# A change to a kernel

A Trainium2 kernel in raw Bass. Each change is traced through the code before it is run; then its result is given, and at the end why.

## The inputs

From the reference program:

~~~python
D_MODEL = 1024
BATCH = 1
SEQ = 512
DEPTH = 2
MEM_LEN = 256
N_MIXERS = 3
HEAD_DIM = 64
N_MIX_HEADS = 12
MIX_WIDTH = N_MIX_HEADS * HEAD_DIM
N_MEM_HEADS = 4
MEM_WIDTH = N_MEM_HEADS * HEAD_DIM
OUT_WIDTH = MIX_WIDTH + MEM_WIDTH
Q_BLOCK = 128
MLA_Q_RANK = 256
MLA_KV_RANK = 128
MLA_NOPE_DIM = 64
MLA_ROPE_DIM = 32
MLA_QK_DIM = MLA_NOPE_DIM + MLA_ROPE_DIM
MLA_V_DIM = 64
ROPE_THETA = 10000.0
MOBA_BLOCK = 256
MOBA_TOPK = 3
D_FF = 2816
CONV_WIDTH = 3
EPS = 1e-6
POS_OFFSET_MAX = 1024
FOX_IN = 3 * MIX_WIDTH + N_MIX_HEADS + MEM_WIDTH
MLA_IN = MLA_Q_RANK + MLA_KV_RANK + MLA_ROPE_DIM + MEM_WIDTH
MOBA_IN = 3 * MIX_WIDTH + MEM_WIDTH
DEPTH_2 = 1
ATTN_WIDTH = D_MODEL // 2
N_Q_HEADS = ATTN_WIDTH // HEAD_DIM
N_KV_HEADS = N_Q_HEADS // 4
Q_PER_KV = N_Q_HEADS // N_KV_HEADS
WINDOW = 128
BLOCK = 128
CONV_CH = D_MODEL // 4
CONV_WIDTH_2 = 31
MEM_WIDTH_2 = D_MODEL // 4
N_MEM_HEADS_2 = MEM_WIDTH_2 // HEAD_DIM
MIX_WIDTH_2 = ATTN_WIDTH + CONV_CH + MEM_WIDTH_2
def setup_inputs(seed=0):
    out = dict(first_inputs(seed))
    for name, value in second_inputs(seed + 1).items():
        if name != "x":
            out[name + "_2"] = value
    return out
def setup_inputs(seed=0):
    import zlib
    import numpy as np
    out = dict(_drawn_inputs(seed))
    spreads = {}
    factors = {'mem_norm': 8.0,
     'mem_q_gain': 8.0,
     'mem_k_gain': 8.0,
     'fox_q_gain': 4.802,
     'fox_k_gain': 4.248,
     'mla_qa_norm': 8.0,
     'mla_kva_norm': 5.012,
     'mla_q_gain': 8.0,
     'mla_k_gain': 8.0,
     'ffn_conv_b': 5.217,
     'g_ffn1_2': 3.58,
     'g_mix_2': 3.976,
     'g_q_2': 8.0,
     'g_k_2': 8.0,
     'sinks_2': 200.0,
     'b_dw_2': 33.816,
     'g_conv_ln_2': 30.685,
     'b_conv_ln_2': 64.0,
     'g_mem_2': 8.0,
     'g_mq_2': 8.0,
     'g_mk_2': 8.0,
     'g_ffn2_2': 3.858}
    for name, (base, spread) in spreads.items():
        noise = np.random.default_rng([zlib.crc32(name.encode()), seed]).standard_normal(out[name].shape)
        drawn = base * np.exp(spread * noise) if base else spread * noise
        out[name] = jnp.asarray(drawn.astype(out[name].dtype))
    for name, factor in factors.items():
        out[name] = (out[name] * factor).astype(out[name].dtype)
    return out
~~~

## The kernel

This version passes the check below. Parts that the changes do not touch are left out, as marked.

~~~python
from contextlib import ExitStack
import numpy as np
from concourse import mybir
F32 = mybir.dt.float32
F32R = mybir.dt.float32r
BF16 = mybir.dt.bfloat16
I32 = mybir.dt.int32
ALU = mybir.AluOpType
ACT = mybir.ActivationFunctionType
AX = mybir.AxisListType.X
T = 512
MEM = 256
# ... lines 13 to 38 left out
def out_parts(first, late):
    return ([(2 * c, first, late) for c in range(OPEN)]
            + [x for c in range(OPEN) for x in ((2 * c, late, 8), (2 * c + 1, first, 8))])
# ... lines 42 to 44 left out
def weight_plan():
# ... lines 46 to 49 left out
    def ffn(gate, up, down, layer, off, mixed=True):
        for s in range(2):
            for p in range(HALF):
                c = 128 * (HALF * s + p)
                if mixed and (s, p) == (0, 0):
                    at = [0, 0]
                    for x, n in FIRST:
                        out((gate, up)[x], layer, (0, off)[x], n, 128 * at[x])
                        at[x] += n
                    continue
# ... lines 60 to 63 left out
    def wide(name, layer, cols, rows=8):
        for k in range(rows):
            for c in cols:
                t.append(None if c is None else (name, layer, 128 * k, c))
# ... lines 68 to 80 left out
            mem("w_mem_kv_2")
        else:
            wide("fox", 0, fox_cols(what, p))
    opened("w_out", 0, OUT_ORDER, rows(0, 4) + out_parts(4, 7))
    ffn("ffn_w_up", "ffn_w_up", "ffn_w_down", 0, FF)
    wide("mla", 0, LAT_COLS)
    wide("mla", 0, (0, 128))
    for g in range(3):
        wide("mla_q", 0, up_cols("mla_q", g), 2)
        wide("mla_kv", 0, up_cols("mla_kv", g), 1)
        if g:
            opened("w_out", 1, OUT_ORDER, rows(0, 2) if g == 1 else rows(2, 5) + out_parts(5, 7))
    ffn("ffn_w_up", "ffn_w_up", "ffn_w_down", 1, FF)
    ffn("w_ffn1_gate_2", "w_ffn1_up_2", "w_ffn1_down_2", 0, 0, False)
    for what, c in BLK_GROUPS:
        if what == "row":
            out("w_in_2", 0, 128 * c)
        else:
            wide("w_in_2", 0, (c, c + 128))
    opened("w_out_2", 0, BLK_ORDER, rows(0, 2) + rows(2, 4) + out_parts(4, 7))
    ffn("w_ffn2_gate_2", "w_ffn2_up_2", "w_ffn2_down_2", 0, 0)
    return t
PARAMS = [("mix0", 8), ("mix1", 8), ("nf0", 8), ("nf1", 8), ("memn", 8), ("f1", 8), ("mix2", 8), ("memn2", 8),
          ("f2", 8), ("mq0", 1), ("mq1", 1), ("foxq", 1), ("gq2", 1), ("gmq2", 1), ("mlaq", 1),
          ("mk0", 1), ("mk1", 1), ("foxk", 1), ("gk2", 1), ("gmk2", 1), ("mlak", 1), ("qa", 2), ("kva", 1),
          ("bf", 12), ("db", 2), ("lg", 2), ("lb", 2), ("sink", 8), ("fr", 24), ("gr", 32),
          ("dw", 62), ("cw0", 132), ("cb0", 44), ("cw1", 132), ("cb1", 44)]
def param_plan():
    at, n = {}, 0
    for name, k in PARAMS:
        at[name] = n
        n += k
    return at, n
WARM = {("pbcast", (0, 1)): 9, ("pscore", (0, 2, 0)): 13,
        ("pscore", (1, 0, 0)): 5, ("pscore", (1, 0, 1)): 10, ("pturn", (1, 0, 0, 0)): 14, ("pscore", (2, 0, 0)): 12}
# ... lines 116 to 122 stand in the diff
        if self.time[-1]:
            self.phases.append(([], []))
            self.time.append(0.0)
        self.phases[-1][0].append((sem, value))
    def takes(self, t):
        self.time[-1] += t
    def raises(self, sem, n):
        self.phases[-1][1].append((sem, n, self.time[-1]))
def size_of(x, cols=1):
    n = 1
# ... lines 133 to 141 stand in the diff
            yield s
    def wait_ge(self, sem, value):
        self.parts[-1].waits_for(sem, value)
    def then_inc(self, sem, n):
        self.parts[-1].raises(sem, n)
        return self
    def took(self, t):
        self.parts[-1].takes(t)
        return self
    def matmul(self, out, a, b, start, stop):
        rows, cols, n = a.shape[0], size_of(a), size_of(b)
        form = (rows > 64, cols > 64)
        t = 0.2 if self.array not in (None, form) else 0.0
        self.array = form
        if b.dtype == F32:
            own = 2 * max(0.109, n / 1200)
        else:
            own = max(n / 2400 + 0.013, 0.109 if b.dtype == F32R else 0.057)
        return self.took(t + (own / 2 if rows == 64 or out.shape[0] == 64 else own))
    def transpose(self, out, a, b):
        t = 0.2 if self.array not in (None, (True, True)) else 0.0
        self.array = (True, True)
        return self.took(t + 0.109)
    def tensor_tensor(self, out, a, b, op):
        n = size_of(out)
        return self.took(0.1 + n / 450 if self.name == "pool" else 0.064 + n / 960)
    def tensor_copy(self, out, a):
        return self.took(0.1 + size_of(out) / 650 if self.name == "pool" else 0.064 + size_of(out) / 960)
    def scalar_tensor_tensor(self, out, a, x, b, op0, op1):
        return self.took(0.12 + size_of(out) / 960)
    def tensor_scalar(self, out, a, x, y, op0, op1=None):
        return self.took(0.12 + size_of(out) / 960)
    def tensor_reduce(self, out, a, axis, op, negate=False):
# ... lines 175 to 184 stand in the diff
        return self.took(0.47)
LANDING = {"pe": 0.23, "dve": 0.17, "act": 0.19, "pool": 0.2, "sp": 3.0}
class Arranged:
    def __init__(self, trials, free, reach, chains):
        self.trials, self.free, self.reach = trials, free, reach
        raised = {}
        self.first, self.node = {}, []
        for e, t in trials.items():
            t.parts = t.parts[:1] + [p for p in t.parts[1:] if p.does()]
            for i, p in enumerate(t.parts):
                self.first[e, i] = len(self.node)
                for f in range(len(p.phases)):
                    self.node.append((e, i, f))
        self.level = {}
        for x, (e, i, f) in enumerate(self.node):
            for sem, n, t in trials[e].parts[i].phases[f][1]:
                self.level[sem] = self.level.get(sem, 0) + n
                raised.setdefault(sem, []).append((self.level[sem], x, t))
        self.after = [[] for _ in self.node]
        self.due = [[] for _ in self.node]
        for x, (e, i, f) in enumerate(self.node):
            if f:
                self.due[x].append((x - 1, None))
            for sem, value in trials[e].parts[i].phases[f][0]:
                y = next(z for z in raised[sem] if z[0] >= value)
                if y[1] != x:
                    self.due[x].append((y[1], y[2]))
        for e, t in trials.items():
            prev = {}
            for i, p in enumerate(t.parts):
                for c in chains(e, p) if e in free else [0]:
                    if c in prev:
# ... lines 217 to 222 stand in the diff
        self.rank()
        self.order = {e: [] for e in trials}
        self.run()
    def took(self, x):
        e, i, f = self.node[x]
        return self.trials[e].parts[i].time[f]
    def rank(self):
        left = [len(d) for d in self.due]
        order, open_ = [], [x for x, n in enumerate(left) if not n]
        while open_:
            x = open_.pop()
            order.append(x)
            for y in self.after[x]:
                left[y] -= 1
                if not left[y]:
                    open_.append(y)
        assert len(order) == len(self.node)
        self.far = [0.0] * len(self.node)
        for x in reversed(order):
            self.far[x] = self.took(x) + LANDING[self.node[x][0]] + max((self.far[y] for y in self.after[x]), default=0.0)
    def run(self):
        end, begun = [None] * len(self.node), [0.0] * len(self.node)
        engines = list(self.trials)
        clock = {e: 0.0 for e in engines}
        todo = {e: list(range(len(self.trials[e].parts))) for e in engines}
        at = {e: None for e in engines}
        def open_at(x):
            t = 0.0
            for y, lag in self.due[x]:
                if end[y] is None:
                    return None
                same = self.node[y][0] == self.node[x][0]
                if lag is None or lag < 0:
                    t = max(t, end[y])
                else:
                    t = max(t, begun[y] + lag + LANDING[self.node[y][0]])
            return t
        def blocked(e, i):
            x = self.first[e, i]
            return any(end[y] is None and self.node[y][0] == e and self.node[y][1] != i
                       for z in range(x, x + len(self.trials[e].parts[i].phases)) for y, lag in self.due[z])
        while any(todo.values()) or any(x is not None for x in at.values()):
            best = None
            for e in engines:
                if at[e] is not None:
                    t = open_at(at[e])
                    if t is not None:
                        t = max(t, clock[e])
                        if best is None or t < best[0]:
                            best = (t, 0.0, e, at[e], None)
                    continue
                reach = self.reach if e in self.free else 1
                found = None
                for i in todo[e][:reach]:
                    t = open_at(self.first[e, i])
                    if t is None or blocked(e, i):
                        continue
                    t = max(t, clock[e])
                    z = (t, -self.far[self.first[e, i]], e, self.first[e, i], i)
                    if found is None or z[:2] < found[:2]:
# ... lines 283 to 292 stand in the diff
                todo[e].remove(i)
                self.order[e].append(i)
            begun[x], end[x] = t, t + self.took(x)
            clock[e] = end[x]
            part = self.trials[e].parts[self.node[x][1]]
            at[e] = x + 1 if self.node[x][2] + 1 < len(part.phases) else None
        self.end = max(clock.values())
    def steps(self, e):
        return [self.trials[e].parts[i].step for i in self.order[e][1:]]
class Signals:
    def __init__(self, nc, ctx, clock):
        self.nc, self.ctx, self.sems, self.count, self.value = nc, ctx, {}, {}, {}
        self.clock, self.when = clock, {}
    def mark(self, name, key, sem=None):
        sem = sem or name
        if sem not in self.sems:
            self.sems[sem] = self.ctx.enter_context(self.nc.semaphore("s_" + sem.replace(".", "_")))
            self.count[sem] = 0
        self.count[sem] += 1
        self.value[name, key] = (self.sems[sem], self.count[sem])
        self.when[name, key] = self.clock[0]
    def __call__(self, name, key):
        return self.value[name, key]
    def sem(self, name):
        return self.sems[name]
class Once:
    def __init__(self, eng):
        self.eng, self.seen = eng, {}
    def wait_ge(self, sem, value):
        if self.seen.get(sem, 0) < value:
            self.seen[sem] = value
            self.eng.wait_ge(sem, value)
class Local:
    def __init__(self, sem):
        self.sem, self.n = sem, 0
# ... lines 328 to 330 left out
class Slots:
    def __init__(self, n, need):
        self.n, self.at, self.of, self.before, self.need = n, -1, {}, {}, need
        self.freed = [[] for _ in range(n)]
    def take(self, key, freed, slot=None):
        if slot is None:
            self.at = (self.at + 1) % self.n
            slot = self.at
        free = None
        while free is not self.freed[slot]:
# ... lines 341 to 345 left out
class Step:
    def __init__(self, kind, key, a):
        self.kind, self.key, self.a = kind, key, a
RAISES = {
# ... lines 350 to 357 left out
    "evac": ("evac.act",),
# ... lines 359 to 387 left out
    "gsilu": ("gated.silu",),
    "gmul": ("gated.mul",),
    "gated": ("gated.act", "gated.dve"),
    "silu": ("silu.act",),
# ... lines 392 to 414 left out
def program(nc, io):
    with ExitStack() as ctx:
# ... lines 417 to 420 left out
        PA, NPAR = param_plan()
# ... lines 422 to 505 left out
        PSA = ctx.enter_context(nc.psum_tensor("PSA", [128, 8, T], F32))
# ... lines 507 to 514 left out
        now = [0.0]
        done = Signals(nc, ctx, now)
# ... lines 517 to 528 left out
        def after(n, f):
            order[0] += 1
            pend.append((now[0] + n, order[0], f))
# ... lines 532 to 537 left out
        def settle():
            while pend and min(y[0] for y in pend) <= now[0]:
# ... lines 540 to 544 left out
        def side_step():
# ... lines 546 to 548 left out
            if cost is None:
                side.pop(0)
                return 0.0
            now[0] += cost
            settle()
            return cost
        def beat(n):
            now[0] += n
# ... lines 557 to 563 left out
        def idle():
            if not side or not side_step():
                now[0] += 1
                settle()
            assert now[0] < 1e5
# ... lines 569 to 571 left out
        def ready(tokens, lag=3):
            return all(t in done.value and done.when.get(t, 0) <= now[0] - lag for t in tokens)
# ... lines 574 to 576 left out
        def need(tokens):
            for t in tokens:
                while t not in done.value:
                    due = [x for x in polls if all(y in done.value for y in x[0])]
                    if due:
                        polls.remove(due[0])
                        due[0][2]()
# ... lines 584 to 593 left out
        def step(kind, key, **a):
            if (kind, key) in WARM:
                warm((kind, key), WARM[kind, key])
            steps.append(Step(kind, key, a))
            for name in RAISES[kind]:
# ... lines 599 to 628 left out
        class Group:
            def __init__(self, name, layer, col, rhs, freed, N=T, row0=0, ks=None):
                self.name, self.layer, self.col, self.rhs, self.N, self.row0 = name, layer, col, rhs, N, row0
                self.ks, self.at = ks or range(len(rhs)), 0
# ... lines 633 to 636 left out
            def tile(self):
                n, k = tiles_at[0], self.ks[self.at]
# ... lines 639 to 643 left out
                self.at += 1
                need(self.rhs[k][2])
                ended = self.at == len(self.ks)
                if ended:
                    held.discard(self.bank)
                if j == UT - 1 or tiles_at[0] == len(plan):
                    unit_read(u)
                    if ended:
                        done.value["dense", self.g] = done("unit", u)
                        done.when["dense", self.g] = now[0]
# ... lines 654 to 656 left out
            def put(self, count):
                for _ in range(count):
                    start = self.at == 0
                    tile = self.tile()
                    step("dense", self.g, tiles=[tile], start=start, stop=self.at == len(self.ks), N=self.N,
                         bank=self.bank)
                    beat(self.N / T)
        class Wide:
# ... lines 665 to 671 left out
            def put(self, halves=1):
                width, n0, K = len(self.cols), tiles_at[0], len(self.parts)
                nt, share = len(self.outs) // halves, len(self.outs) // len(self.banks)
                for half in range(halves):
                    tokens = range(nt * half, nt * half + nt)
                    for k in range(K):
# ... lines 678 to 681 left out
                        if half == 0:
                            for x, c in enumerate(self.cols):
                                assert plan[n + x] == (None if c is None else (self.name, self.layer, 128 * k, c))
# ... lines 685 to 697 left out
                        if stop:
                            if not ends:
                                done.mark("dense", self.g, "dense")
                            else:
                                done.value["dense", self.g] = done("unit", u)
                                done.when["dense", self.g] = now[0]
# ... lines 704 to 714 left out
        class Norm:
            def __init__(self, name, X, gain, N=T, acc=None, free=None, parts=None):
                self.name, self.X, self.gain, self.N, self.free = name, X, gain, N, free
                self.acc = ACC[:, :] if acc is None else acc
# ... lines 719 to 741 left out
            def feed(self, c, got):
                self.got[c] = got
                if self.free is not None:
# ... lines 745 to 765 left out
        class Pair:
            def __init__(self, q, k, v, tiles, chunk, got, cum=None, sink=None, lag=3, wants=0, limit=T):
# ... lines 768 to 771 left out
                for i, (k0, nk, masks) in enumerate(tiles):
# ... lines 773 to 790 left out
        class Unit:
# ... lines 792 to 798 left out
            def of(self, bufs, at, x):
                return bufs[at[0]][:, 256 * x:256 * x + self.width] if self.shared else bufs[at[x]][:, 0:self.width]
# ... lines 801 to 814 left out
        class Pairs:
            def __init__(self, jobs, free):
                self.jobs, self.free, self.at = jobs, free, {}
# ... lines 818 to 821 left out
            def end(self, n):
                return (self.id, n, len(self.jobs[n].units) - 1)
            def last(self, n, signal):
                return (signal, self.end(n))
            def score(self, n, u):
# ... lines 827 to 829 left out
                self.at[key] = t = Unit(job.units[u], pick_pair(att_ring), job.spare)
                held.update(t.banks)
                for x, b in enumerate(t.banks):
# ... lines 833 to 835 left out
                def rest():
# ... lines 837 to 839 left out
                    if job.sealed(u) and job.sink is not None:
# ... lines 841 to 852 left out
            def turn(self, n, u):
                job, key = self.jobs[n], (self.id, n, u)
                need([("pexp.act", key + (1,))])
                t = self.at[key]
                t.copied = [("pcopy.act", key + (1,))] + ([] if t.shared else [("pcopy.dve", key + (0,))])
                for n_, b in enumerate(t.banks[0:t.parts]):
# ... lines 859 to 863 left out
                def copies():
# ... lines 865 to 870 left out
                    if t.shared:
                        both = lambda bufs, at: bufs[at[0]][:, :].rearrange("p (x k) -> p x k", x=2)[:, :, 0:t.width]
# ... lines 873 to 879 left out
            def values(self, n, u):
                job, key, jkey, ckey = self.jobs[n], (self.id, n, u), (self.id, n), (self.id, self.jobs[n].chunk)
                t = self.at[key]
# ... lines 883 to 898 left out
            def recip(self, n):
                job, jkey = self.jobs[n], (self.id, n)
                S = PSTAT[pstats.of[jkey]]
                step("precip", jkey, job=job, S=S, last=self.end(n))
                i = tmp.take(("inv", jkey), [("pbcast.pe", jkey)])
                step("pwide", jkey, S=S, inv=TMP[i], before=tmp.before["inv", jkey])
            def mix(self, n):
# ... lines 906 to 909 left out
                step("pmul", key, last=self.end(n), F=F, h=h, free=free)
# ... lines 911 to 946 left out
        def projection(name, layer, order, first, late, rhs, norm, att):
            opened = {}
            def fed(d, c):
                added(name, layer, c, first, d)
                norm.got[c] = ("project.dve", (name, layer, c, first))
# ... lines 952 to 955 left out
            for c, n0, n1 in out_parts(first, late):
                if n0 == first:
# ... lines 958 to 960 left out
                    opened[c] = Group(name, layer, 128 * c, rhs, lambda g, c=c: [("project.dve", (name, layer, c, first))],
                                      ks=order[first:])
# ... lines 963 to 969 left out
            for n, c in enumerate(range(3, KC)):
                after(0.5 + 1.3 * n, lambda c=c: norm.square(c))
                after(1.7 + 1.3 * n, lambda c=c: norm.add(c))
        def ffn(f, gate, up, down, layer, off, last, conv, weight, norm, between=None):
            ring[:], aux_ring[:] = [0, 1, 2, 3, 4], [5, 6]
            pace[0] = 0.0
            for s in range(2):
                parts = []
                for q in range(HALF):
# ... lines 979 to 982 left out
                    freed = [[("conv.dve", (key, x))] for x in range(2)] if conv else [[("silu.act", key)], [("gated.mul", key)]]
                    def up_group(x):
                        return dense(cols[x][0], layer, cols[x][1], last.out, freed[x])
                    first = (s, q) == (0, 0)
                    opened = []
                    if first and f != 2:
# ... lines 989 to 992 left out
                    elif first:
                        opened = [up_group(x) for x in range(2)]
                    for x in range(2):
                        g, b = opened[x] if first else up_group(x)
# ... lines 997 to 1001 left out
                        elif not x:
                            step("silu", key, g=g, bank=b)
# ... lines 1004 to 1011 left out
                if s == 1 and norm is not None:
                    norm.free = [hn_done]
                for c in range(KC):
                    g, b = dense(down, layer, 128 * c, parts, [("down.dve", (f, s, c))], row0=128 * HALF * s)
                    step("down", (f, s, c), g=g, bank=b, c=c, weight=weight)
                    if s == 1:
                        if norm is not None:
# ... lines 1019 to 1029 left out
        def wide(norm, name, cols, outs, banks, copies, use, freed=lambda g: [], take=lambda g: (None, []), halves=1, lag=3):
            d = Wide(name, 0, cols, norm.out, outs, banks, lambda g: [("evac.act", (g, halves - 1))] + freed(g))
            g, got = d.g, []
            if halves == 2:
                for h in range(2):
                    psum.freed[banks[h]] = [("evac.act", (g, h))]
            def evac(h):
# ... lines 1037 to 1042 left out
                step("evac", (g, h), copies=c[h * n:h * n + n], before=before,
                     got=[("totalc.act", norm.name), ("half" if h < halves - 1 else "dense", g)])
                after(lag, lambda: use(g, dst, h))
            for h in d.put(halves):
                after(0.3, lambda h=h: evac(h))
            return g
        def up(name, p, parts, copies, take, each):
# ... lines 1050 to 1052 left out
            width, units = 128 * sum(c is not None for c in cols), [n0 // UT + k for k in range(len(parts))]
            for k in range(len(parts)):
                for x, c in enumerate(cols):
                    assert plan[n0 + UT * k + x] == (None if c is None else (name, 0, 128 * k, c))
# ... lines 1057 to 1060 left out
            def evac(t, bank):
                need(before)
                step("evac", (g, t), copies=copies(dst, t, PS[bank][:, 0:width]), before=before,
                     got=[("dense", (g, t)), ("rnorm.dve", (g_lat, 0))])
                each(g, dst, t)
            for t in range(4):
                bank = pick(1, aux_ring)[0]
                psum.take(("up", g, t), [("evac.act", (g, t))], bank)
                step("up", (g, t), n=n0, parts=parts, t=t, out=PS[bank][:, 0:width])
                done.mark("dense", (g, t), "dense")
                if t == 3:
                    for u in units:
                        done.value["unit", u] = done("dense", (g, t))
                        done.when["unit", u] = now[0]
                    split_to(units[-1] + 1 + AHEAD)
                after(0.3, lambda t=t, bank=bank: evac(t, bank))
# ... lines 1077 to 1108 left out
        def roots(g, F, h, S, out=None, lag=1.5):
            c = F.roots[h][0]
            out = S[:, 3, c] if out is None else out[:, c]
# ... lines 1112 to 1130 left out
        def heads(g, F, got, dsts, h0=0, h1=None, lags=(2, 2, 3.5, 4, 2.5), S=None):
            h1, end = (len(F.squares), True) if h1 is None else (h1, h1 == len(F.squares))
            part = slice(h0, h1 if h1 < len(F.squares) else None)
            if S is None and h0 == 0:
                ss.take(g, [("tnorm.dve", (g, len(F.scales) - 1))])
            before, S = ([], S) if S is not None else (ss.before[g], SS[ss.of[g]])
# ... lines 1137 to 1153 left out
            def scale():
# ... lines 1155 to 1158 left out
                if end:
# ... lines 1160 to 1174 left out
        def mem_kv(m, mem, banks, take):
# ... lines 1176 to 1178 left out
            kv_got[m] += [("qsplit.dve", (dense_at[0], c)) for c in range(2)] + [("evac.act", (dense_at[0] + 1, 0))]
            wide(mem, name, (0, 128), outs[0], banks[0:1],
                 lambda Y: [(Y[:, t, :], outs[0][t], RX[:, 1 + m, t:t + 1]) for t in range(2)],
                 lambda g, Y, h: heads(g, by_heads(Y, 2), lambda h: ("evac.act", (g, 0)), [
# ... lines 1183 to 1215 left out
        def mq_use(g, Y, h):
            gates(g)
            for h in range(2):
                unscaled(g, by_heads(Y, 4), lambda h: ("evac.act", (g, 0)), mq_chunks(0, par("mq0"))(Y), h, QR[:, 0, :])
# ... lines 1220 to 1240 left out
        for what, p in FOX_GROUPS:
# ... lines 1242 to 1244 left out
            elif what == "v":
                for x in range(2):
                    pair_got[2 * p + x].append(("evac.act", (dense_at[0], 1)))
                g = wide(norm, "fox", fox_cols(what, p), two, banks, scaled(two), lambda g, V, h: None, halves=2,
                         take=lambda g, p=p: (VP[p % 2], [att.last(2 + 2 * (p - 2) + 1, "pvals.pe")] if p > 1 else []))
            else:
# ... lines 1251 to 1253 left out
                g = wide(norm, "fox", fox_cols(what, p), two, banks, scaled(two),
                         lambda g, Y, h, qh=qh, ql=ql, kh=kh, kl=kl, used=used: heads(
                             g, by_heads(Y, 4), lambda h: ("evac.act", (g, h)),
# ... lines 1257 to 1276 left out
        def lat_use(g, Y, h):
            step("krope", 0, got=("evac.act", (g, 0)))
            Yt = Y.rearrange("p (t x) d -> p t (x d)", t=4)
            for x, gain in enumerate((par("qa", 0), par("qa", 1), par("kva"))):
                after(3 + 0.6 * x, lambda x=x, gain=gain: turn(g, x, ("evac.act", (g, 0)), (
# ... lines 1282 to 1285 left out
            after(1.5, lambda: heads(g, F, lambda h: ("evac.act", (g, 0)), [], lags=(1, 1, 3, 2, 1.2), S=LATR))
# ... lines 1287 to 1300 left out
        wide(norm, "mla", (0, 128), outs, banks, scaled(outs),
             lambda g, Y, h: unscaled(g, by_heads(Y, 4), lambda h: ("evac.act", (g, h)), mq_chunks(0, par("mq1"))(Y), h,
# ... lines 1303 to 1330 left out
        for gr in range(3):
            until(lat[0][2] + lat[1][2], 1)
            def queries(g, Y, t, gr=gr):
# ... lines 1334 to 1337 left out
                squares(g, F, t, ("evac.act", (g, t)))
# ... lines 1339 to 1347 left out
            def keys(g, Y, t, gr=gr):
# ... lines 1349 to 1357 left out
                if t % 2:
                    squares(g, F, t // 2, ("evac.act", (g, t)))
# ... lines 1360 to 1362 left out
            def finish_heads(g, F, lag, out=None, gr=gr):
# ... lines 1364 to 1370 left out
                def scale():
                    for h, (dst, src, R) in enumerate(F.scales):
# ... lines 1373 to 1394 left out
            for x in range(2):
                p = 2 * gr + x
                pair_got[p] += [("qsplit.dve", (g, 2 * x + y)) for g in (gq, gk) for y in range(2)] + [("evac.act", (gk, 3))]
# ... lines 1398 to 1401 left out
                first = list(ends)
                if x:
                    first = first + [("qsplit.dve", (gk, 1))]
                when(first + free, go, 0)
# ... lines 1406 to 1466 left out
        def kv_use(g, Y, h):
            if h:
# ... lines 1469 to 1474 left out
                heads(g, F, lambda h: ("evac.act", (g, 1)),
                      [([yt[:, t, :] for t in range(4)], BK[0][:, :], BK[1][:, :], par("gk2"), lambda: [])], lags=(2, 2, 3.5, 7, 2.5))
        def q_use(p):
            return lambda g, Y, h: unscaled(
                g, by_heads(Y, 4, Q_ROT), lambda h: ("evac.act", (g, h)),
# ... lines 1480 to 1485 left out
        roots_of = {what: dense_at[0] + n for n, what in enumerate(BLK_GROUPS)}
        for n, j in enumerate(jobs):
# ... lines 1488 to 1490 left out
        for c, j in enumerate(jobs[4:]):
# ... lines 1492 to 1497 left out
        for what, c in BLK_GROUPS:
            if what == "row":
                glu(c)
                continue
            banks, two = halved([0, 1])
            if what == "kv":
                for got in pair_got:
                    got += [("qsplit.dve", (dense_at[0], 0)), ("evac.act", (dense_at[0], 1))]
# ... lines 1506 to 1515 left out
            else:
# ... lines 1517 to 1519 left out
                use = lambda g, Y, h: unscaled(g, by_heads(Y, 4), lambda h: ("evac.act", (g, h)),
# ... lines 1521 to 1533 left out
        arranged = []
        def trial(eng):
            return isinstance(eng, Trial)
        def turns(eng, name):
            return eng.turns(steps) if trial(eng) else arranged[0].steps(name)
        def tensor(pe):
            w = pe if trial(pe) else Once(pe)
            for s in turns(pe, "pe"):
                k, key, a = s.kind, s.key, s.a
                if k == "dense":
# ... lines 1544 to 1546 left out
                    out, n_k = PS[a["bank"]][:, 0:a["N"]], len(a["tiles"])
                    for c, (n, xh, xl, got) in enumerate(a["tiles"]):
# ... lines 1549 to 1577 left out
                elif k == "up":
# ... lines 1579 to 1581 left out
                    for n, (h, l, got) in enumerate(a["parts"]):
# ... lines 1583 to 1597 left out
                    pe.matmul(PS[a["bank"]][:, 0:nm.N], ONES, nm.acc, start=True, stop=True).then_inc(done.sem("total.pe"), 1)
# ... lines 1599 to 1608 left out
                elif k == "qturn":
# ... lines 1610 to 1613 left out
                    for t, y in enumerate(a["ins"]):
# ... lines 1615 to 1626 left out
                elif k == "pscore":
# ... lines 1628 to 1631 left out
                    if a["u"] == 0:
# ... lines 1633 to 1635 left out
                        if job.cum is not None:
# ... lines 1637 to 1639 left out
                    def mark():
                        for m, (col, mask) in enumerate(marks):
# ... lines 1642 to 1647 left out
                    if job.cum is not None:
                        for m, (i, col, k0, nk, masks) in enumerate(tile.subs):
# ... lines 1650 to 1653 left out
                    opens = not leads and job.cum is None
                    for n, (qx, kx) in enumerate(((0, 0), (0, 1), (1, 0))):
                        for m, (i, col, k0, nk, masks) in enumerate(tile.subs):
# ... lines 1657 to 1716 left out
        def vector(dve):
# ... lines 1718 to 1721 left out
            for s in turns(dve, "dve"):
                k, key, a = s.kind, s.key, s.a
# ... lines 1724 to 1756 left out
                    w.wait_ge(*done("ssq.act", key))
                    dve.tensor_reduce(a["out"], a["Q"], AX, ALU.add).then_inc(done.sem("ssum.dve"), 1)
                elif k == "rlog":
                    S = a["S"]
                    for t in a["got"]:
                        w.wait_ge(*done(*t))
                    for c, d, plus in a["parts"]:
                        v = S[:, 0, c]
                        if plus is not None:
                            w.wait_ge(*done("ssum.dve", ("kr", 0)))
                            vt = v.rearrange("p (t h) -> p t h", t=4)
                            dve.tensor_tensor(vt, vt, plus[:, :].unsqueeze(2).broadcast_to([128, 4, 4]),
                                              ALU.add).then_inc(v_in.sem, v_in.up())
                            w.wait_ge(v_in.sem, v_in.n)
                        x = dve.tensor_scalar(S[:, 1, c], v, 1 / d, EPS, ALU.mult, ALU.add)
                    x.then_inc(done.sem("rnorm.in"), 1)
                elif k == "rnorm":
                    z, R = (a["S"][:, i, a["c"]] for i in (1, 2))
                    w.wait_ge(*done("rnorm.act", key))
                    dve.tensor_tensor(z, z, R, ALU.mult).then_inc(v_in.sem, v_in.up())
                    w.wait_ge(v_in.sem, v_in.n)
                    stt(z, z, -0.5, R, ALU.mult, ALU.mult).then_inc(v_in.sem, v_in.up())
                    w.wait_ge(v_in.sem, v_in.n)
                    stt(a["out"], z, 1.5, R, ALU.add, ALU.mult).then_inc(done.sem("rnorm.dve"), 1)
                elif k == "tnorm":
                    for t in a["got"]:
                        w.wait_ge(*done(*t))
                    dve.tensor_tensor(a["dst"], a["src"], a["R"], ALU.mult).then_inc(done.sem("tnorm.dve"), 1)
                elif k == "qsplit":
                    w.wait_ge(*done("qsplit.act", key))
                    if a["gain"] is None:
                        z = dve.tensor_tensor(a["l"], a["src"], a["h"], ALU.subtract)
                    else:
                        w.wait_ge(s_gain, 6)
                        z = stt(a["l"], a["src"], a["gain"], a["h"], ALU.mult, ALU.subtract)
                    z.then_inc(done.sem("qsplit.dve"), 1)
                elif k == "gatein":
                    Z = GATE[0]
                    w.wait_ge(*done("dense", a["g"]))
                    w.wait_ge(*done(*a["total"]))
                    for t in range(4):
                        z = stt(Z[:, t, :], a["banks"][t], RX[:, 0, t:t + 1], par("bf", 0, n=12), ALU.mult, ALU.add)
                    z.then_inc(done.sem("gate.in"), 1)
                elif k == "gatelow":
                    Z, L = GATE
                    w.wait_ge(*done("gate.act", key))
                    dve.tensor_scalar(Z[:, :, :], Z[:, :, :], 0.0, None, ALU.min).then_inc(v_in.sem, v_in.up())
                    w.wait_ge(v_in.sem, v_in.n)
                    dve.tensor_tensor(Z[:, :, :], Z[:, :, :], L[:, :, :],
                                      ALU.subtract).then_inc(done.sem("gate.dve"), 1)
                elif k == "cum":
                    B = PS[a["bank"]][0:12, :]
                    w.wait_ge(s_cumz, 1)
                    w.wait_ge(*done("cum.pe", key))
                    for x in range(2):
                        dve.tensor_scalar(CUM[64 * x:64 * x + 12, :], B, -1.0, None, ALU.mult).then_inc(v_in.sem, v_in.up())
                    for x in range(2):
                        if not x:
                            w.wait_ge(v_in.sem, v_in.n - 1)
                        z = stt(CUM[64 * x + 32:64 * x + 44, :], B, -1.0, CUM[0:12, :], ALU.mult, ALU.subtract)
                    z.then_inc(done.sem("cum.dve"), 1)
                elif k == "pmax":
                    for t in a["before"]:
                        w.wait_ge(*done(*t))
                    w.wait_ge(*done("pscore.pe", a["tile"]))
                    job, tile, xs = a["job"], a["t"], a["xs"]
                    tops = tile.tops(xs, a["S"])
                    for n, (top, src) in enumerate(tops):
                        m = dve.tensor_reduce(top, src, AX, ALU.max, negate=True)
                        if job.roots:
                            m.then_inc(v_in.sem, v_in.up())
                    if job.roots:
                        root, got = job.roots
                        top, nt = a["S"][:, xs, 0, tile.rows], tile.rows.stop - tile.rows.start
                        w.wait_ge(v_in.sem, v_in.n)
                        for t in got:
                            w.wait_ge(*done(*t))
                        m = dve.tensor_tensor(top, top, root[:, xs, tile.rows], ALU.mult)
                        if job.sink is not None:
# ... lines 1836 to 1847 left out
                elif k == "precip":
# ... lines 1849 to 1851 left out
                    if a["job"].sink is not None:
# ... lines 1853 to 1870 left out
                    dve.tensor_tensor(x, PS[a["bank"]][:, :], x, ALU.add).then_inc(done.sem("project.dve"), 1)
# ... lines 1872 to 1880 left out
                elif k == "gmul":
# ... lines 1882 to 1885 left out
                    if a["conv"]:
                        w.wait_ge(*done("gated.silu", key))
                        w.wait_ge(*done("conv.dve", (key, 1)))
                    else:
                        w.wait_ge(*done("silu.act", key))
# ... lines 1891 to 1900 left out
                    stt(x, PS[a["bank"]][:, :], a["weight"], x, ALU.mult, ALU.add).then_inc(done.sem("down.dve"), 1)
# ... lines 1902 to 1945 left out
                    dve.tensor_tensor(HX[key][:, 30:30 + T], PS[a["bank"]][:, :], SG[key],
                                      ALU.mult).then_inc(done.sem("glu_b.dve"), 1)
# ... lines 1948 to 1987 left out
        def scalar(act):
# ... lines 1989 to 1991 left out
            for s in turns(act, "act"):
                k, key, a = s.kind, s.key, s.a
# ... lines 1994 to 2015 left out
                elif k == "total":
                    nm = a["norm"]
                    w.wait_ge(*done("total.pe", key))
                    act.activation(nm.acc, PS[a["bank"]][:, 0:nm.N], ACT.Ln, bias=EPSC[:, 0:1],
                                   scale=1.0 / D).then_inc(a_in.sem, a_in.up())
                    w.wait_ge(a_in.sem, a_in.n)
                    act.activation(nm.acc, nm.acc, ACT.Exp, scale=-0.5).then_inc(done.sem("total.act"), 1)
                elif k == "totalc":
                    n = a["norm"].N // 128
                    w.wait_ge(*done("totalc.pe", key))
                    act.activation(a["out"], PS[a["bank"]][:, 0:2 * n].rearrange("p (t x) -> p t x", x=2)[:, :, 0], ACT.Ln,
                                   bias=EPSC[:, 0:1], scale=1.0 / D).then_inc(a_in.sem, a_in.up())
                    w.wait_ge(a_in.sem, a_in.n)
                    act.activation(a["out"], a["out"], ACT.Exp, scale=-0.5).then_inc(done.sem("totalc.act"), 1)
                elif k == "evac":
# ... lines 2031 to 2036 left out
                    x.then_inc(done.sem("evac.act"), 1)
# ... lines 2038 to 2042 left out
                elif k == "rlog":
                    z, R = (a["S"][:, i, a["c"]] for i in (1, 2))
                    w.wait_ge(*done("rnorm.in", key))
                    act.activation(R, z, ACT.Ln).then_inc(a_in.sem, a_in.up())
                    w.wait_ge(a_in.sem, a_in.n)
                    act.activation(R, R, ACT.Exp, scale=-0.5).then_inc(done.sem("rnorm.act"), 1)
                elif k == "qhigh":
# ... lines 2050 to 2053 left out
                    act.activation(a["h"], a["src"], ACT.Copy,
                                   scale=1.0 if a["gain"] is None else a["gain"]).then_inc(done.sem("qsplit.act"), 1)
                elif k == "gate":
# ... lines 2057 to 2060 left out
                    act.activation(L, L, ACT.Exp, scale=-1.0).then_inc(a_in.sem, a_in.up())
                    w.wait_ge(a_in.sem, a_in.n)
                    act.activation(L, L, ACT.Ln, bias=EPSC[:, 1:2]).then_inc(done.sem("gate.act"), 1)
                elif k == "pexp":
# ... lines 2065 to 2068 left out
                    for i, col, k0, nk, masks in a["t"].subs:
                        z = act.activation(a["P"][:, col:col + nk], a["src"][:, col:col + nk], ACT.Exp, bias=St[:, x, 0, i:i + 1],
# ... lines 2071 to 2082 left out
                elif k == "psink":
                    St = a["S"]
                    w.wait_ge(*done("pmax.dve", a["last"]))
                    for x in range(2):
                        z = act.activation(St[:, x, 2, :], St[:, x, 0, :], ACT.Exp, bias=par("sink", a["job"].sink[x]))
# ... lines 2088 to 2101 left out
                elif k == "silu":
# ... lines 2103 to 2105 left out
                    act.activation(CV[cv.of[key, 0]][:, :], PS[a["bank"]][:, :],
                                   ACT.Silu).then_inc(done.sem("silu.act"), 1)
                elif k == "gsilu":
                    A = CV[cv.of[key, 0]]
                    w.wait_ge(*done("conv.dve", (key, 0)))
                    act.activation(A[:, :], A[:, :], ACT.Silu).then_inc(done.sem("gated.silu"), 1)
# ... lines 2112 to 2117 left out
                elif k == "sines":
                    R = a["A"][:, 288:480]
                    w.wait_ge(*done("angles.dve", 4))
                    act.activation(R, R, ACT.Sin).then_inc(done.sem("sines.act"), 1)
                elif k == "glu_a":
                    w.wait_ge(*done("scale.dve", a["g"]))
                    act.activation(SG[key], PS[a["bank"]][:, :], ACT.Sigmoid).then_inc(done.sem("glu_a.act"), 1)
# ... lines 2125 to 2129 left out
                elif k == "lnroot":
# ... lines 2131 to 2134 left out
                    act.activation(R[:, :], PS[a["bank"]][:, :], ACT.Ln, bias=EPSC[:, 0:1],
                                   scale=1 / 256).then_inc(a_in.sem, a_in.up())
                    w.wait_ge(a_in.sem, a_in.n)
                    act.activation(R[:, :], R[:, :], ACT.Exp, scale=-0.5).then_inc(done.sem("lnroot.act"), 1)
                elif k == "lnlog":
# ... lines 2140 to 2144 left out
                    act.activation(SG[n], SG[n], ACT.Exp, scale=-1.0).then_inc(a_in.sem, a_in.up())
                    w.wait_ge(a_in.sem, a_in.n)
                    act.activation(SG[n], SG[n], ACT.Ln, bias=EPSC[:, 1:2]).then_inc(done.sem("lnlog.act"), 1)
                elif k == "lnsig":
                    n = a["n"]
                    w.wait_ge(*done("lnsig.dve", n))
                    act.activation(SG[n], SG[n], ACT.Exp).then_inc(done.sem("lnsig.act"), 1)
# ... lines 2152 to 2157 left out
        def gpsimd(pool):
# ... lines 2159 to 2178 left out
            def turned(y, A, B, M, out):
                n, d = A.shape[1], A.shape[2] // 2
                M4 = [m.rearrange("p a (b c) -> p a b c", b=2) for m in M]
                for m, (x, tab) in enumerate(((y[:, :, 0:d], A), (y[:, :, d:2 * d], B))):
# ... lines 2183 to 2186 left out
            for s in turns(pool, "pool"):
                k, key, a = s.kind, s.key, s.a
                if k == "rtab":
# ... lines 2190 to 2195 left out
                    for x, parts in enumerate(((CS[:, 0], CS[:, 1]), (NS, CS[:, 0]))):
                        for y, part in enumerate(parts):
# ... lines 2198 to 2200 left out
                            for q, (tab, nh) in enumerate(((Q_ROT, 4), (K_ROT, 2))):
# ... lines 2202 to 2233 left out
        def sync(sp):
            w = sp if trial(sp) else Once(sp)
            first = PA["dw"]
            sp.dma_start(PAR[:, 0:first], io["par"][:, 0:first]).then_inc(s_par, 16)
            for c in range(KC):
                if c % 2 == 0:
                    sp.dma_start(RAW[c // 2][:, :], io["w"][c // 2]).then_inc(s_raw[c // 2], 16)
                sp.dma_start(XT[:, c, :], io["x"][:, c, :]).then_inc(s_x[c], 16)
            sp.dma_start(PT[1][:, 0:140], io["const"]).then_inc(s_const, 16)
            sp.dma_start(MT[:, :, :], io["mem"][0]).then_inc(s_mem[0], 16)
            for u in range(KC // 2, NRAW):
                sp.dma_start(RAW[u][:, :], io["w"][u]).then_inc(s_raw[u], 16)
            sp.dma_start(TRI, io["tri"]).then_inc(s_tri, 16)
            sp.dma_start(CB[:, :], io["cb"]).then_inc(s_cb, 16)
            sp.dma_start(PAR[:, first:], io["par"][:, first:]).then_inc(s_parb, 16)
            sp.dma_start(POSI[:, :, :], io["pos"]).then_inc(s_pos, 16)
            for s in turns(sp, "sp"):
                k, key, a = s.kind, s.key, s.a
                if k == "split" and key + NRAW < n_units:
                    u = key + NRAW
                    w.wait_ge(*done("split.act", key))
                    w.wait_ge(*done("split.dve", key))
                    sp.dma_start(RAW[u % NRAW][:, :], io["w"][u]).then_inc(s_raw[u % NRAW], 16)
                elif k == "memload":
                    w.wait_ge(*done("part.act", ("mem0", KC - 1)))
                    w.wait_ge(*done("part.dve", ("mem0", KC - 1)))
                    w.wait_ge(*done("square.act", ("mem0", KC - 1)))
                    sp.dma_start(MT[:, :, :], io["mem"][1]).then_inc(s_mem[1], 16)
                elif k == "store":
                    w.wait_ge(*done(*a["got"]))
                    sp.dma_start(io["out"][:, key, :], XT[:, key, :]).then_inc(s_out, 16)
            sp.wait_ge(s_out, 16 * KC)
        trials = {}
        for name, run in (("pe", tensor), ("dve", vector), ("act", scalar), ("pool", gpsimd), ("sp", sync)):
            trials[name] = Trial(name)
            run(trials[name])
        for count in (v_in, a_in, g_in):
# ... lines 2271 to 2277 stand in the diff
        block.scalar(scalar)
        block.gpsimd(gpsimd)
        block.sync(sync)
def lay_out(x):
    f = {k: np.asarray(v) for k, v in x.items()}
    fox = f["fox_w_in"][0]
    pad = np.zeros((D, 116), fox.dtype)
    mla = f["mla_w_in"][0]
    kr = mla[:, 384:416]
    w2 = f["w_in_2"][0]
    o2 = f["w_out_2"][0]
    q2 = w2[:, 0:512].reshape(D, 2, 4, 64).transpose(0, 2, 1, 3).reshape(D, 512)
    src = {
        "w_mem_kv": f["w_mem_kv"], "w_mem_kv_2": f["w_mem_kv_2"][0],
        "fox": np.concatenate([fox[:, 2304:2316], pad, fox[:, :2304], fox[:, 2316:]], 1),
        "mla": np.concatenate([mla[:, 416:], kr, kr, kr, kr, mla[:, :384]], 1),
        "mla_q": f["mla_w_q_up"][0], "mla_kv": f["mla_w_kv_up"][0],
        "w_out_2": np.concatenate([o2[0:512].reshape(2, 4, 64, D).transpose(1, 0, 2, 3).reshape(512, D), o2[512:]]),
        "w_in_2": np.concatenate([w2[:, 1024:1280], w2[:, 768:1024], q2, w2[:, 512:768], w2[:, 1280:]], 1),
    }
    def tile(key):
        if key is None:
            return 0.0
        name, layer, r, c = key
        a = src[name] if name in src else f[name][layer]
        return a[r:r + 128, c:c + 128]
    plan = weight_plan()
    n = (len(plan) + UT - 1) // UT
    w = np.zeros((n, 128, 128 * UT), np.float32)
    for i, key in enumerate(plan):
        w[i // UT, :, 128 * (i % UT):128 * (i % UT) + 128] = tile(key)
    def cols(a):
        return a.reshape(-1, 128).T
    def twice(a):
        return np.concatenate([a, a]).reshape(128, 1)
# ... lines 2313 to 2337 left out
    parts = [p[name] for name, _ in PARAMS]
# ... lines 2339 to 2353 left out
def kernel(**inputs):
# ... lines 2355 to 2358 left out
    io = {k: nc.dram_tensor(f"in_{k}", v.shape, mybir.dt.from_np(v.dtype), kind="ExternalInput").ap()
          for k, v in laid.items()}
    io["out"] = nc.dram_tensor("out_x", (128, KC, T), F32, kind="ExternalOutput").ap()
# ... lines 2362 to 2365 left out
~~~

## The check

Each version is built for the chip and then run in the instruction-level simulator with its race detector on. The run must end, and the outputs must be finite and agree with the reference within bounds. A version can fail by a data race, a semaphore race, a deadlock, NaN or inf, wrong values, a read of memory that it has not written, or a refusal by the build. The simulator fills memory that was never written with NaN and refuses most reads of bytes that still belong to an earlier tile.

## Change 1, to the kernel above

~~~diff
--- before.py
+++ after.py
@@ -116,7 +116,7 @@
 class Part:
     def __init__(self, kind, key, step):
         self.kind, self.key, self.step, self.phases = kind, key, step, [([], [])]
-        self.time = [0.0]
+        self.time, self.section = [0.0], None
     def does(self):
         return self.time[-1] > 0 or self.phases[0] != ([], [])
     def waits_for(self, sem, value):
@@ -133,9 +133,11 @@
     for k in x.shape[cols:]:
         n *= k
     return n
+TABLED = {ACT.Exp: "log", ACT.Ln: "log", ACT.Silu: "silu", ACT.Sigmoid: "sigmoid", ACT.Sin: "sin"}
 class Trial:
     def __init__(self, name):
         self.name, self.parts, self.array = name, [Part("", 0, None)], None
+        self.table, self.sections = None, 0
     def turns(self, steps):
         for s in steps:
             self.parts.append(Part(s.kind, s.key, s))
@@ -175,10 +177,19 @@
         return self.took(0.064 + size_of(a) / 960)
     def reciprocal(self, out, a):
         return self.took(0.064 + size_of(out) / 160)
+    def tabled(self, table):
+        if table != self.table:
+            self.table = table
+            self.sections += 1
+            self.took(1.3)
+        self.parts[-1].section = self.sections
     def activation(self, out, a, f, bias=0.0, scale=1.0, accum_out=None):
+        if f in TABLED:
+            self.tabled(TABLED[f])
         return self.took(0.1 + size_of(out) / 1220 + (0.18 if accum_out is not None else 0.0))
     def preload_act_table_set(self, name):
-        return self.took(1.3)
+        self.tabled("log")
+        return self
     def memset(self, out, value):
         return self.took(0.1 + size_of(out) / 960)
     def dma_start(self, out, a):
@@ -217,6 +228,15 @@
                         j = prev[c]
                         self.due[self.first[e, i]].append((self.first[e, j] + len(t.parts[j].phases) - 1, -1.0))
                     prev[c] = i
+            if e in free:
+                behind, now = [], []
+                for i, p in enumerate(t.parts):
+                    if p.section is None:
+                        continue
+                    if now and t.parts[now[-1]].section != p.section:
+                        behind, now = now, []
+                    self.due[self.first[e, i]] += [(self.first[e, j] + len(t.parts[j].phases) - 1, -1.0) for j in behind]
+                    now.append(i)
         for x, d in enumerate(self.due):
             for y, t in d:
                 self.after[y].append(x)
@@ -283,10 +303,6 @@
                         found = z
                 if found and (best is None or found[0] < best[0]):
                     best = found
-            if not best:
-                for e in engines:
-                    p = self.trials[e].parts
-                    print(e, at[e] is not None and (p[self.node[at[e]][1]].kind, p[self.node[at[e]][1]].key, self.node[at[e]], [self.node[y] + (p2.kind, p2.key) for y, l in self.due[at[e]] if end[y] is None for p2 in [self.trials[self.node[y][0]].parts[self.node[y][1]]]]), [(p[i].kind, p[i].key,blocked(e,i)) for i in todo[e][:3]])
             assert best, "nothing can begin"
             t, _, e, x, i = best
             if i is not None:
@@ -2271,7 +2287,7 @@
             count.n = 0
         def chains(e, p):
             return [("kind", p.kind)]
-        arranged.append(Arranged(trials, ("dve", "act"), 12, chains))
+        arranged.append(Arranged(trials, ("dve",), 12, chains))
         block = ctx.enter_context(nc.Block())
         block.tensor(tensor)
         block.vector(vector)
~~~

### Trace

1. Hunks in order.
 - `Part.__init__` gains `section = None`.
 - `TABLED` maps five activation functions to table names. `Trial` gains `table` and `sections`.
 - `Trial.tabled` adds 1.3 on a change of table. `activation` calls it for tabled functions, and `preload_act_table_set` calls it with "log".
 - `Arranged.__init__` gains a block under `if e in free` that ties sections together through `self.due`.
 - A debug print ahead of `assert best` goes.
 - The free set shrinks from `("dve", "act")` to `("dve",)`.
 No buffer, bank, semaphore, slot or shape is named by any hunk. What can change is the order in which the vector and scalar queues are emitted.

2. Names first. `TABLED` is built at module level from `ACT`, bound at the top of the file. `Exp`, `Ln`, `Silu`, `Sigmoid` and `Sin` are all members used in `scalar`. `Copy` is absent from the table, so `if f in TABLED` skips it. The Trial constructor sets `table` to None and `sections` to 0 before any use. Part 0 exists from the constructor, so a preload issued ahead of `turns` finds `self.parts[-1]`. Nothing here raises.

3. Does the preload still behave as a chained call? Before it returned `self.took(1.3)`, which is self. Now it calls `tabled("log")` and returns self. First trip: table None differs from "log", so sections becomes 1 and 1.3 is added. A second "log" function adds nothing. A Silu adds 1.3 and makes sections 2. On the real engine object the method is the library's own, so this is cost accounting only.

4. Could the extra 1.3 split a part into different phases? `waits_for` opens a new phase when `self.time[-1]` is nonzero. In `activation` the 1.3 arrives together with the activation's own positive time and before the following `then_inc`. A phase that was nonzero stays nonzero, and a phase with no activation is untouched. The phase count, `does()` and the recorded (sem, n) pairs are as before, while raise times move later. So the levels in `level` and `raised`, which pick the part that meets each wait, are unaltered.

5. The section block. It runs only for `e in free`, which is now the vector trial alone. `tabled` is reached from `activation` and `preload_act_table_set`; the printed vector branches call neither. With `p.section` None for each such part, the `continue` is taken, `behind` and `now` stay empty, and no edge is added. The local name `now` in this method is not the list `now = [0.0]` in `program`, which is another scope. This block is inert.

6. The scalar queue now has `reach` 1, and `chains(e, p) if e in free else [0]` gives every act part the one chain 0. Part 1 is due after part 0, part 2 after part 1, and so on to the last. `steps("act")` then returns the parts in step order, the order in which the trial itself was traced. Each act semaphore is raised in the order that `done.mark` counted it. For example, the third "evac" step marks evac.act value 3 and is emitted third. Under the old code same-kind chains gave that; the total order gives it too.

7. The `Local` counter `a_in`: lines such as `act.activation(R, z, ACT.Ln).then_inc(a_in.sem, a_in.up())` followed by `w.wait_ge(a_in.sem, a_in.n)` count at emission. After the trials `count.n = 0` resets `v_in`, `a_in` and `g_in`. In the real pass the first pair raises to 1 and waits for 1, whichever step comes first. The log-then-exp pairs on one queue therefore keep their wait, which an in-order queue needs for its own read after write.

8. Can the scheduler reach `assert best` with nothing to begin? Take the lowest undone step. If its waits lie in earlier steps or earlier in the same step, an in-order engine is at that part and proceeds. Only the vector engine can leap ahead. The dangerous form is this: dve begins part j ahead of i, stops inside j on an act phase, and act, now strictly ordered, stands behind something that needs i. `blocked` looks over all phases but only for deps on the same engine.

9. Which dve parts wait on another engine after work has begun?
 - `rlog`: its `got` waits precede any work; its later wait is `ssum.dve`, the same engine, so `blocked` covers it.
 - `rnorm`, `tnorm`, `qsplit`, `gatein`, `gatelow` and `cum`: the foreign waits come before the first operation, and the rest are `v_in`.
 - `pmax`: after the `tensor_reduce` it waits for `got` of `job.roots`. The constructor lines that fill it are left out. The roots are made by `rnorm`, which raises rnorm.dve; if that is the token, `blocked` covers it.
 - `gmul`: its waits, as printed, precede its visible work.
 No printed branch shows a cross-engine wait in mid-part with an act target. Whether a left-out one does cannot be read.

10. Could an act step wait on a later step, hidden so far by reordering? Tokens are gathered through `need` and `ready`, which require `t in done.value`, or follow marks already made, so the printed uses point backwards. `evac` takes in `wide` a "totalc.act" token and a "half" or "dense" token already marked by `put`, and in `up` a "dense" and a "rnorm.dve" token. `psink` waits on `pmax.dve` of the last tile. pe, pool and sp already run in step order, which requires those queues' waits to be satisfiable that way. No forward wait is seen.

11. Does a different dve order uncover a missing wait? The new timings move `far` and the choice among 12 parts, so dve order may differ. The Trainium skill says a vector read after write on the same engine needs a semaphore. The printed pairs have one: `rnorm` waits on `v_in.n`, `tnorm` on its `got` tokens, `cum` on `v_in.n - 1` before it reads `CUM[0:12, :]`, and `pmax` on `v_in.n`. Slot reuse carries explicit tokens such as `tmp.before` and `psum.freed`. These waits travel with the step wherever it lands. `Once` drops a wait only if that engine already waited for at least that value, which holds in any emitted order.

12. Cross-engine hazards that leaned on the old act order: a consumer waits on the specific semaphore of its producer kind. Where a wait on one act kind covered another by luck, step order tends to keep the earlier step earlier. Table use is also safe: the order of Silu against Exp changes cost; the skill page on ScalarE says the back end places a load before each activation needing one.

13. Weighing. The hunks alter a cost model and make one queue stricter; operands, values and waits are the same. The riskiest effect is the altered vector order against the now fixed scalar queue, giving either an unsatisfied mid-part wait (step 8) or an uncovered vector hazard (step 11). The first is closed for printed branches by `blocked` with `rlog`/`pmax` deps, the second by the per-step `w.wait_ge(*done(*t))` lines. The left-out dve branches leave some doubt, with a deadlock ahead of a race. The forecast is a pass.

Verdict before the run: it passes the check (chance of passing: 82 in 100).

### Result

The version failed with a data race.

~~~text
PsumBankConflict: PSUM bank conflict (core 0): DVE READ(PSA) and the earlier Activation READ(PSA) both use PSUM bank 0, partitions 0-31, and nothing orders them: the earlier instruction is Activation instruction #47 and engine DVE is only synchronized with Activation instructions through #46.
Prior Instruction I-18324 : ACT Activation wait:S[s_dense]>=8 out=[dt.float32@YB0_set:[[1024, 128], [1, 256]]] in=[dt.float32@PSA_set:[[4096, 128], [1, 256]], 0, dt.float32@RX_set:[[12, 128], [1, 1]], 0] func=ActivationFunctionType.Copy 
Current Instruction I-12585 : DVE TensorScalarPtr wait:S[s_totalc_act]>=1 out=[dt.float32@GATE0_set:[[48, 128], [1, 12]]] in=[dt.float32@PSA_set+256:[[4096, 128], [1, 12]], dt.float32@RX_set:[[12, 128], [1, 1]], dt.float32@PAR_set+87:[[583, 128], [1, 12]]] op0=AluOpType.mult reverse0=False op1=AluOpType.add reverse1=False apply_transpose=False is_tensor_scalar_addr=False is_scalar_tensor_tensor=True is_tensor_tensor_scan=False negate_second_output=False 
~~~

## Trying a fix

The message names two unordered reads of PSUM bank 0. Activation #47, the Copy scaled by `RX` that waits for `s_dense` 8, is an `evac` read of columns 0 to 255. The DVE instruction is the first `stt` of `gatein`, which reads 12 columns from 256 into `GATE[0]`. `gatein` waits only for "dense" and its `total` token, `s_totalc_act` 1, and the DVE knows the scalar queue only through #46. Neither token covers the evacuation. A DVE step placed earlier, whose wait lay beyond the evacuation, likely supplied the order before. The new costs and `Arranged(trials, ("dve",), 12, chains)` moved the queues and likely removed that accident. The repair must make `gatein` wait for its own group's evacuation. `mq_use` names that token `("evac.act", (g, 0))`, and `krope` already takes one.

~~~diff
--- before.py
+++ after.py
@@ -1810,4 +1810,5 @@
                     Z = GATE[0]
                     w.wait_ge(*done("dense", a["g"]))
+                    w.wait_ge(*done("evac.act", (a["g"], 0)))
                     w.wait_ge(*done(*a["total"]))
                     for t in range(4):
~~~

The token counts the last copy of the evacuation, so all four bank reads of `evac` end before `gatein` starts. `mq_use` is scheduled by `evac` itself, so the wait points to an earlier step and comes before any work of `gatein`; no cycle follows. The key is right if `gates(g)` hands on that `g`, which is likely. The main risk is another shared bank in a left-out branch whose order was also accidental, now shown by the new queues. Chance of passing: 74 in 100.

The patched version passed the check.

The pass confirms that `gatein` waiting for its group's `evac` closes the reported pair, and that the wait adds no deadlock. It does not show which line of the change removed the old order, and it was not run on a chip. The key and the four copies rest on left-out lines. The patch cures the fault and keeps the change whole. It gives up overlap between `gatein` and `evac` on different banks. No printed line shows another place to mend.

## Why change 1 failed

Deciding rule: PSUM is guarded by bank and quadrant, reads against reads included, and disjoint columns do not help. This comes from the Trainium skill's PSUM page.

The passing kernel has the same `gatein` lines, so only its emitted order, together with the waits of other steps, can have protected them. On a chip, overlapping reads go wrong: the page reports the error and wrong data for ScalarE-read with VectorE-read.

The trace in hindsight. Step 12 went wrong: "a consumer waits on the specific semaphore of its producer kind". Two readers of one bank are not producer and consumer, and no step asked whether they are ordered. Its next sentence, on cover "by luck", looks only at the scalar order: such cover can also come from the wait of another DVE step, which may now be emitted after the reader. Step 11 asked about a missing wait only for vector read-after-write pairs and slot reuse. Step 9 looked at `gatein` but checked only that its waits precede its work, not what they cover.

The printed code showed the gap. `mq_use` calls `gates(g)` on the group that `evac` copies, and the waits of `gatein` name no evacuation. Having granted in step 11 that the vector order may differ, the trace should have treated that pair as open.

Step 1's "No buffer, bank" is true of the text of the hunks, but the reordering reaches every bank shared by two engines. Step 13's closing by "per-step" waits therefore does not hold. The deadlock doubt did not materialise: the patched version, with the same arranging code, passed.

To carry over. When a change alters the emitted order of the engine queues, list every pair of accesses by two different engines among TensorE, ScalarE and VectorE to one PSUM bank and quadrant, two reads included, and demand that waits order them. Waiting on the same producer does not order two readers on different engines.
